# A change to a kernel

A Trainium2 kernel in raw Bass. Each change is traced through the code before it is run; then its result is given, and at the end why.

## The inputs

From the reference program:

~~~python
D_MODEL = 1024
BATCH = 1
SEQ = 1024
DEPTH = 1
DEC_BATCH = 8
DEC_SEQ = 1
PAST_LEN = 1024
PAGE_SIZE = 128
MIX_WIDTH = D_MODEL
HEAD_DIM = 64
CONV_A_WIDTH = MIX_WIDTH // 4
CONV_A_KERNEL = 31
H_DELTA = (3 * MIX_WIDTH) // (8 * HEAD_DIM)
H_FOX = (3 * MIX_WIDTH) // (8 * HEAD_DIM)
DELTA_WIDTH = H_DELTA * HEAD_DIM
FOX_WIDTH = H_FOX * HEAD_DIM
SHORT_CONV = 4
DELTA_CHUNK = 64
Q_BLOCK = 128
FORGET_BIAS_INIT = 2.0
D_FF = ((-(-8 * D_MODEL // 3) + 255) // 256) * 256
SPLITS = [
    CONV_A_WIDTH,
    2 * CONV_A_WIDTH,
    2 * CONV_A_WIDTH + 3 * DELTA_WIDTH,
    2 * CONV_A_WIDTH + 4 * DELTA_WIDTH,
    2 * CONV_A_WIDTH + 4 * DELTA_WIDTH + H_DELTA,
    2 * CONV_A_WIDTH + 4 * DELTA_WIDTH + 2 * H_DELTA,
    2 * CONV_A_WIDTH + 4 * DELTA_WIDTH + 2 * H_DELTA + 3 * FOX_WIDTH,
]
N_IN = SPLITS[-1] + H_FOX
kernel_name = 'hymba_conformer_gdn_fox_step'
~~~

The reference program's inputs, by name, type and shape:

~~~text
x_prompt: float32 [1, 1024, 1024]
x_sample: float32 [8, 1, 1024]
cache_k: float32 [1, 80, 128, 6, 64]
cache_v: float32 [1, 80, 128, 6, 64]
cache_logf: float32 [1, 80, 128, 6]
page_table: int32 [8, 8]
state_conv_a: float32 [1, 8, 30, 256]
state_conv_b: float32 [1, 8, 3, 1152]
state_delta: float32 [1, 8, 6, 64, 64]
w_in: float32 [1, 1024, 3218]
conv_a_w: float32 [1, 31, 256]
conv_a_b: float32 [1, 256]
ln_a_g: float32 [1, 256]
ln_a_b: float32 [1, 256]
conv_b_w: float32 [1, 4, 1152]
a_log: float32 [1, 6]
dt_bias: float32 [1, 6]
norm_b_g: float32 [1, 64]
f_bias: float32 [1, 6]
w_out: float32 [1, 1024, 1024]
g_pre_mix: float32 [1, 1024]
g_post_mix: float32 [1, 1024]
g_pre_ffn: float32 [1, 1024]
g_post_ffn: float32 [1, 1024]
w_gate: float32 [1, 1024, 2816]
w_up: float32 [1, 1024, 2816]
w_down: float32 [1, 2816, 1024]
~~~

## The kernel

This version passes the check below. Parts that the changes do not touch are left out, as marked.

~~~python
from contextlib import ExitStack
import concourse.bass as bass
import numpy as np
from concourse import mybir
F32 = mybir.dt.float32
F32R = mybir.dt.float32r
I32 = mybir.dt.int32
ALU = mybir.AluOpType
ACT = mybir.ActivationFunctionType
AX_X = mybir.AxisListType.X
P = 128
D = 1024
SEQ = 1024
NS = 8
T = SEQ + NS
KD = D // P
# ... lines 17 to 20 left out
HD = 64
H = 6
PAIRS = H // 2
DW = H * HD
# ... lines 25 to 29 left out
NC = SEQ // P
# ... lines 31 to 37 left out
NV = DW + 3 * H
FIRST_TILES = COL_BETA // P
QC_TILES = 2 * DW // P
NPROJ = FIRST_TILES + QC_TILES
T_A, T_GATE, T_QB, T_KB, T_VB, T_Z, T_QC, T_KC = 0, 2, 4, 7, 10, 13, 16, 19
# ... lines 43 to 53 left out
O_PROJ = O_VTOK + 9 * NV * 4 + 24
O_H = O_PROJ + NPROJ * T * 4
O_W = O_H + 2 * KD * T * 4
O_END = 229344
COLS = KD * T * 4
# ... lines 59 to 72 left out
def semaphores(nc, ctx, *names):
    got = [nc.alloc_semaphore(n) for n in names]
    ctx.own.extend(got)
    return got
def constants(nc, m):
    off = O_CONST
# ... lines 79 to 112 left out
    assert off <= O_VTOK, off
def fox_sample_tensors(nc, m):
    at = nc.alloc_sbuf_tensor_at
# ... lines 116 to 121 left out
    off = past + 288
    assert off + 192 + PAIRS * NS * 2 * 4 <= O_END
# ... lines 124 to 129 left out
def first_delta_tensors(nc, m):
    tile = [P, 2 * PAIRS, HD]
    size = 2 * PAIRS * HD * 4
    at = nc.alloc_sbuf_tensor_at
# ... lines 134 to 142 left out
    assert 5 * size <= (T_GATE - T_A) * T * 4
    m.d_far = O_W + 2 * size
    assert 2 * size <= 4096 and 2 * size <= T * 4
def output_weights(nc, m):
    at = nc.alloc_sbuf_tensor_at
    far = O_H + COLS
# ... lines 149 to 152 left out
    assert lo_at[in_first - 1] + 4096 <= O_END and lo_at[KD - 1] + 4096 <= O_H
    assert lo_at[3] + 4096 <= O_FOX
# ... lines 155 to 166 left out
def load_rows(eng, m, c, to, signal):
    for e in range(2):
        src = m.rows_dram[e, :, c].unsqueeze(0).broadcast_to([HD, 2, 2 * PAIRS * HD])
        eng.dma_start(to[e * HD:(e + 1) * HD].rearrange("p k n t -> p k (n t)"), src).then_inc(signal, 16)
# ... lines 171 to 173 left out
class RowNorm:
    def __init__(self, nc, ctx, tag, off):
        at = nc.alloc_sbuf_tensor_at
        self.sums, self.mean, self.root, self.work = [
            at(f"{tag}_{t}", [P, NC + 1], F32, offset=off + n * 64) for n, t in enumerate(("sums", "mean", "root", "work"))]
        self.squared, self.with_eps, self.rooted, self.inverted, self.chain = semaphores(
            nc, ctx, *[f"{tag}_{n}" for n in ("squared", "with_eps", "rooted", "inverted", "chain")])
        self.steps = 0
    def square(self, act, src, junk, c, n):
        act.activation(junk, src, ACT.Square, accum_out=self.sums[0:n, c:c + 1]).then_inc(self.squared, 1)
# ... lines 184 to 228 left out
        at = nc.alloc_sbuf_tensor_at
        self.raw = [at(f"{tag}_raw{s}", [P, KD, P], F32, offset=off + s * 4096) for s in range(2)]
        self.lo = [at(f"{tag}_wlo{s}", [P, KD, P], F32R, offset=off + s * 4096) for s in range(2)]
        self.hi = [at(f"{tag}_whi{s}", [P, KD, P], F32R, offset=off + 8192 + s * 4096) for s in range(2)]
        self.end = off + 16384
def load_norm_rows(nc, m, h_hi, h_lo):
# ... lines 235 to 242 stand in the diff
        w_lo = at("wv_lo", [P, KD, NV], F32R, offset=off + 2 * KD * NV * 4)
        off += 3 * KD * NV * 4
        g_rows = at("ld_g_rows", [P, D], F32, offset=off)
        x = [at(f"ld_x{s}", [P, D], F32, offset=off + 4096 + s * 4096) for s in range(4)]
# ... lines 247 to 250 left out
        assert off + 34048 <= O_H
# ... lines 252 to 254 left out
        ps_t = [ctx.enter_context(nc.psum_tensor(f"ld_ps_t{s}", [P, KD, P], F32)) for s in range(2)]
        ps = ctx.enter_context(nc.psum_tensor("ps_rows", [P, 4, 512], F32))
        (ident_in, g_in, const_in, params_in, gate_cols_in, w_hi_cut, w_lo_cut, scaled, turned, hi_done, lo_done, multiplied, copied,
         cleared, cols_turned, cols_done, warm, next_cut) = semaphores(
             nc, ctx, "ident_in", "ld_g_in", "const_in", "params_in", "wv_gate_cols_in", "wv_hi_cut", "wv_lo_cut", "ld_scaled",
# ... lines 260 to 265 stand in the diff
        HALF_D, HALF_K = D // 2, KD // 2
        w_in = semaphores(nc, ctx, *[f"wv_in{k}" for k in range(KD)])
        w = m.w_in[0].rearrange("(k p) n -> p k n", p=P)
        with nc.Block() as block:
# ... lines 270 to 276 stand in the diff
                sp.dma_start(x[0][:, 0:HALF_D], m.x_prompt[0, 0:P, 0:HALF_D]).then_inc(part_in, 16)
                sp.dma_start(x[0][:, HALF_D:D], m.x_prompt[0, 0:P, HALF_D:D]).then_inc(x_in[0], 16)
                sp.dma_start(g_rows[:], m.g_pre_mix[0:1, :].to_broadcast([P, D])).then_inc(g_in, 16)
                sp.dma_start(m.ident[:], m.tables[0]).then_inc(ident_in, 16)
                sp.dma_start(raw[:, :, DW + H:NV], w[:, :, COL_BETA:COL_QC]).then_inc(gate_cols_in, 16)
# ... lines 282 to 286 left out
                    load(c)
                for s in range(2):
                    sp.dma_start(ring.raw[s][:], w[:, :, s * P:(s + 1) * P]).then_inc(next_in[s], 16)
                sp.wait_ge(const_in, 17 * 16)
            @block.gpsimd
# ... lines 292 to 297 stand in the diff
                    pool.dma_start(rows_a[r:r + KD, :], v.rearrange("l (k p) -> (l k) p", p=P)).then_inc(params_in, 16)
                for v, r in ((m.conv_a_b, CONV_A_B), (m.ln_a_g, LN_G), (m.ln_a_b, LN_B)):
                    pool.dma_start(rows_a[r:r + 2, :], v.rearrange("l (k p) -> (l k) p", p=P)).then_inc(params_in, 16)
                pool.dma_start(rows_a[CONV_A_W:N_COLS_A, :],
                               m.conv_a_w.rearrange("l w (k p) -> (l w k) p", p=P)).then_inc(params_in, 16)
# ... lines 303 to 314 left out
                for n, t in enumerate((m.eye64, m.keep64)):
                    pool.dma_start(t[:], m.tables[9 + n, :, HD:P]).then_inc(const_in, 16)
                pool.wait_ge(cleared, 2)
# ... lines 318 to 320 left out
            def _(act):
                def square(c):
                    n = rows_of(c)
                    act.wait_ge(x_in[c % 4], 16 * (c // 4 + 1))
                    if c >= 3:
                        act.wait_ge(turned, c - 2)
                    norm.square(act, x[c % 4][0:n], xs[c % 3][0:n], c, n)
                    norm.take_root(act, c, c, n)
                def turn(c):
# ... lines 330 to 341 stand in the diff
                    act.wait_ge(w_in[k], 16)
                    act.copy(w_hi[:, k], raw[:, k]).then_inc(w_hi_cut, 1)
                act.wait_ge(part_in, 16)
                act.activation(xs[0][:, 0:HALF_D], x[0][:, 0:HALF_D], ACT.Square, accum_out=norm.work[:, 1:2]).then_inc(
                    part_squared, 1)
# ... lines 347 to 353 left out
                act.copy(h_hi[:, 0:HALF_K, tokens(0)], ps_t[0][:, 0:HALF_K]).then_inc(part_hi, 1)
                cut_high(1)
                act.wait_ge(turned, 1)
                act.copy(h_hi[:, HALF_K:KD, tokens(0)], ps_t[0][:, HALF_K:KD]).then_inc(hi_done, 1)
# ... lines 358 to 364 left out
                for c in range(1, tiles):
                    if c + 1 < tiles:
                        square(c + 1)
                    turn(c)
                    if c >= 2:
# ... lines 370 to 376 stand in the diff
                def scale(c):
                    n = rows_of(c)
                    norm.take_mean(dve, c, n)
                    norm.invert(dve, c, c, n)
                    dve.wait_ge(norm.inverted, c + 1)
                    if c == 0:
                        dve.wait_ge(g_in, 16)
                    dve.scalar_tensor_tensor(out=xs[c % 3][0:n], in0=x[c % 4][0:n], scalar=norm.factor(c, n),
                                             in1=g_rows[0:n], op0=ALU.mult, op1=ALU.mult).then_inc(scaled, 1)
                def turn(c):
                    n = rows_of(c)
# ... lines 388 to 393 stand in the diff
                dve.wait_ge(warm, 1)
                def cut_low(k):
                    dve.wait_ge(w_hi_cut, k + 1)
                    dve.tensor_tensor(w_lo[:, k], raw[:, k], w_hi[:, k].bitcast(F32), ALU.subtract).then_inc(w_lo_cut, 1)
# ... lines 398 to 405 left out
                for cols, signal in ((slice(0, HALF_D), part_scaled), (slice(HALF_D, D), scaled)):
# ... lines 407 to 410 left out
                dve.tensor_tensor(h_lo[:, 0:HALF_K, tokens(0)], ps_t[0][:, 0:HALF_K],
                                  h_hi[:, 0:HALF_K, tokens(0)].bitcast(F32), ALU.subtract).then_inc(part_lo, 1)
                cut_low(1)
                dve.wait_ge(hi_done, 1)
                dve.tensor_tensor(h_lo[:, HALF_K:KD, tokens(0)], ps_t[0][:, HALF_K:KD],
                                  h_hi[:, HALF_K:KD, tokens(0)].bitcast(F32), ALU.subtract).then_inc(lo_done, 1)
                for k in (2, 3):
                    cut_low(k)
                scale(1)
                for k in (4, 5, 6, 7):
                    cut_low(k)
                for c in range(1, tiles):
# ... lines 423 to 428 stand in the diff
                dve.tensor_copy(m.cols_a[:], ps_t[1][:, 0, 0:N_COLS_A]).then_inc(cols_done, 1)
                dve.tensor_copy(m.cols_b[:], ps_t[1][:, 1, 0:N_COLS_B]).then_inc(cols_done, 1)
            @block.tensor
            def _(pe):
                def turn(c):
                    n = rows_of(c)
                    pe.wait_ge(scaled, c + 1)
                    if c >= 2:
                        pe.wait_ge(lo_done, c - 1)
                    for k in range(KD):
                        last = pe.transpose(ps_t[c % 2][:, k, 0:n], xs[c % 3][0:n, k * P:(k + 1) * P], m.ident[0:n, 0:n])
                    last.then_inc(turned, 1)
                def multiply(c, blocks):
                    n = rows_of(c)
                    if c == 0 and blocks[-1] < HALF_K:
                        pe.wait_ge(part_lo, 1)
                    else:
                        pe.wait_ge(lo_done, c + 1)
                    if c >= 4:
                        pe.wait_ge(copied, c - 3)
                    for k in blocks:
                        if c == 0:
                            pe.wait_ge(w_lo_cut, k + 1)
                        hi, lo = h_hi[:, k, tokens(c)], h_lo[:, k, tokens(c)]
                        for i, (a, b) in enumerate(((hi, w_hi), (hi, w_lo), (lo, w_hi))):
                            last = pe.matmul(ps[0:n, c % 4, 0:NV], a, b[:, k], start=(k == 0 and i == 0),
# ... lines 455 to 460 stand in the diff
                pe.wait_ge(ident_in, 16)
                for blocks, ready, signal in ((range(HALF_K), part_scaled, part_turned),
                                              (range(HALF_K, KD), scaled, turned)):
                    pe.wait_ge(ready, 1)
                    for k in blocks:
                        last = pe.transpose(ps_t[0][:, k], xs[0][:, k * P:(k + 1) * P], m.ident[:])
                    last.then_inc(signal, 1)
                multiply(0, range(4))
                multiply(0, (4, 5))
                turn(1)
                multiply(0, (6, 7))
                for c in range(1, tiles):
                    if c + 1 < tiles:
                        turn(c + 1)
                    if c == tiles - 1:
                        pe.wait_ge(params_in, 15 * 16)
                        pe.wait_ge(lo_done, tiles - 1)
# ... lines 478 to 484 stand in the diff
        at = nc.alloc_sbuf_tensor_at
        ring, w_in = begun
        ctx.own.extend(w_in)
        w = m.w_in[0].rearrange("(k p) n -> p k n", p=P)
        order = list(range(T_Z)) + [T_QC + j for j in range(PAIRS)] + [T_KC + j for j in range(PAIRS)] + [
            T_Z + j for j in range(PAIRS)]
        N = len(order)
        column = lambda s: order[s] * P if order[s] < FIRST_TILES else COL_QC + (order[s] - FIRST_TILES) * P
# ... lines 493 to 495 left out
        chunk = lambda c: slice(c * P, (c + 1) * P) if c < NC else slice(T - P, T)
        class Place:
            def __init__(self, start, end):
                self.at, self.end = start, end
            def __call__(self, name, shape):
# ... lines 501 to 505 left out
                assert self.at <= self.end, name
# ... lines 507 to 514 left out
        in_k = Place(of_tile(T_KC), O_H)
# ... lines 516 to 532 left out
        assert in_a.at <= of_tile(T_A) + 4 * 2 * NS * (KA - 1) + 4 * NS * NPAGE * H
# ... lines 534 to 547 left out
        main = [ctx.enter_context(nc.psum_tensor(f"pc_main{s}", [P, NG, 512], F32)) for s in range(2)]
        side = [ctx.enter_context(nc.psum_tensor(f"pc_side{s}", [P, 512], F32)) for s in range(2)]
        (w_hi, w_lo, multiplied, act_out, conv_links, b_conv, b_raw, silu_done, squared, u_done, zeroed, a_conv,
         a_samples, b_samples, states_in, sum_rooted, sum_inverted, a_squared, a_eps, a_rooted,
         a_inverted, a_centred, a_scaled, filled, emptied_dve, emptied_act, chain, stored, a_stored, b_stored) = semaphores(
             nc, ctx, *["pc_" + n for n in (
                 "w_hi", "w_lo", "multiplied", "act_out", "conv_links", "b_conv", "b_raw", "silu_done", "squared", "u_done",
# ... lines 555 to 557 left out
        k_stored = semaphores(nc, ctx, *[f"pc_k_stored{b0}" for b0 in range(2)])
        args, exps, ones, logs, gates_done, later_summed, own_done, k_own_stored, gates_stored, inv_hi, head_cut = semaphores(
            nc, ctx, *["gt_" + n for n in ("args", "exps", "ones", "logs", "done", "later_summed", "own_done", "k_own_stored", "stored", "inv_hi", "head_cut")])
        cum_exps, beta_exp_done = semaphores(nc, ctx, "gt_cum_exps", "gt_beta_exp")
        (first_kept, first_argued, first_decayed, first_scaled, first_q_exp, first_qd, first_lower, first_qk, first_chosen,
         first_t_done) = semaphores(nc, ctx, *["d0_" + n for n in (
# ... lines 564 to 566 left out
        group = lambda g: slice(g * TG, (g + 1) * TG)
# ... lines 568 to 571 left out
        raw_gates = m.vtok[:, :, DW:NV]
# ... lines 573 to 600 left out
        number = {what: n for n, what in enumerate(side_work)}
# ... lines 602 to 610 left out
        with nc.Block() as block:
            @block.sync
            def _(sp):
# ... lines 614 to 619 left out
                sp.dma_start(m.o_v_p[0, 0].rearrange("(c p) h d -> p c (h d)", p=P), m.vtok[:, 0:NC, 0:DW]).then_inc(
                    stored, 16)
                sp.dma_start(m.o_v_s[0, :, 0].rearrange("b h d -> b (h d)"), m.vtok[0:NS, NC, 0:DW]).then_inc(
# ... lines 623 to 631 left out
                sp.wait_ge(multiplied, 21)
# ... lines 633 to 683 left out
            def _(pe):
                def fill(n):
# ... lines 686 to 689 left out
                    if kind == "own_v":
                        for j in range(PAIRS):
                            last = pe.transpose(bank[:, j * NS:(j + 1) * NS], m.vtok[0:NS, NC, j * P:(j + 1) * P],
# ... lines 693 to 768 left out
                    elif kind == "cums":
                        wait_emptied(pe, number["gates",])
                        for n0, table in enumerate((m.block_cumul, m.block_later, m.head_ones)):
# ... lines 772 to 780 left out
                    elif kind == "c_rows":
                        wait_emptied(pe, number["c_sum",])
                        wait_emptied(pe, number["cums",])
                        for n0, t in enumerate((neg_c[:].rearrange("p h t -> p (h t)"), m.cums[:].rearrange("p c n -> p (c n)"),
                                                m.gb[:, 1].rearrange("p c b i -> p (c b i)"))):
                            last = pe.transpose(bank[0:H * NC, n0 * P:(n0 + 1) * P], t, m.ident[:])
                    elif kind == "gram":
                        b, = what
                        wait_emptied(pe, number["spread", 2 * PAIRS - 1, NG - 1])
                        for i in range(PAIRS):
                            for e in range(2):
                                rows, cols = slice(e * HD, (e + 1) * HD), slice(b * HD, (b + 1) * HD)
# ... lines 793 to 810 left out
                for s in range(N):
                    if s > 0:
                        pe.wait_ge(w_lo, s)
                    if s >= 2:
                        wait_taken(pe, s - 2)
                    for k in range(KD):
                        for n, (a, c) in enumerate(((ring.hi, h_hi), (ring.hi, h_lo), (ring.lo, h_hi))):
# ... lines 818 to 820 left out
                        if k == KD - 1:
                            last.then_inc(multiplied, 1)
# ... lines 823 to 825 left out
            def _(act):
                def cut(s):
                    act.wait_ge(w_in[s % 2], 16 * (s // 2 + 1))
                    if s >= 2:
                        act.wait_ge(multiplied, s - 1)
                    act.copy(ring.hi[s % 2][:], ring.raw[s % 2][:]).then_inc(w_hi, 1)
                def take(s):
                    act.wait_ge(multiplied, s + 1)
                    t = order[s]
# ... lines 835 to 884 left out
                for s in range(1, N):
                    if s + 1 < N:
                        act.wait_ge(multiplied, s)
# ... lines 888 to 967 left out
            def _(dve):
# ... lines 969 to 973 left out
                def cut(s):
                    dve.wait_ge(w_hi, s)
                    dve.tensor_tensor(ring.lo[s % 2][:], ring.raw[s % 2][:], ring.hi[s % 2][:].bitcast(F32),
                                      ALU.subtract).then_inc(w_lo, 1)
# ... lines 978 to 995 left out
                def conv(s):
                    j = s - CONV[0]
                    ps, tile = main[s % 2], m.proj[:, T_QB + j]
# ... lines 999 to 1003 left out
                    dve.wait_ge(multiplied, s + 1)
                    dve.tensor_copy(raw_b[:, j], ps[:, 2, SEQ - KB + 1 - 2 * TG:TG]).then_inc(b_raw, 1)
                    link(dve.tensor_scalar(out, ps[:, :, 0:TG], w_b(j, 3), None, ALU.mult))
                    for n, tap in enumerate((2, 1, 0)):
                        back = n + 1
                        dve.scalar_tensor_tensor(out=out[:, 1:NG, 0:back], in0=ps[:, 0:NG - 1, TG - back:TG],
                                                 scalar=w_b(j, tap), in1=out[:, 1:NG, 0:back], op0=ALU.mult, op1=ALU.add)
                        link(dve.scalar_tensor_tensor(out=out[:, :, back:TG], in0=ps[:, :, 0:TG - back],
                                                      scalar=w_b(j, tap), in1=out[:, :, back:TG], op0=ALU.mult,
                                                      op1=ALU.add))
                    last = dve.scalar_tensor_tensor(out=tile[:, SEQ:T], in0=ps[:, 2, SEQ - 2 * TG:TG], scalar=w_b(j, 3),
# ... lines 1015 to 1024 left out
                def lower_inverse(g):
                    bank, n = empty("inv", g), 512 if g < 2 else NS
                    dve.wait_ge(inv_hi, g + 1)
                    cols = slice(g * 512, g * 512 + n)
# ... lines 1029 to 1065 left out
                for s in range(1, N):
# ... lines 1067 to 1092 left out
                    if s == 20:
                        for g in range(NG):
                            bank, n = empty("a_spread", g), 512 if g < 2 else NS
                            cols = slice(g * 512, g * 512 + n)
# ... lines 1097 to 1138 left out
                    elif s in (16, 17):
                        tap_some(4)
                        assert s == 16 or done[0] == 2 * KA, done
# ... lines 1142 to 1167 left out
                    if s == 21:
                        dve.wait_ge(first_scaled, 1)
                        dve.wait_ge(multiplied, s)
# ... lines 1171 to 1182 left out
def delta_rule(nc, m):
    with Phase(nc) as ctx:
        at = nc.alloc_sbuf_tensor_at
        W = 2 * PAIRS * HD
        spaces = [[O_H + KD * T * 4, O_W], [m.d_far, O_TAIL_KV], [m.d_near, O_PROJ + T_QB * T * 4]]
# ... lines 1188 to 1213 left out
        ps = ctx.enter_context(nc.psum_tensor("dl_ps", [P, 8, 512], F32))
        heads = lambda b: ps[:, b, 0:W].rearrange("p (n t) -> p n t", n=2 * PAIRS)
        stage = (4, 5)
        update, out = 6, 7
        half = lambda e: slice(e * HD, (e + 1) * HD)
# ... lines 1219 to 1225 left out
        (state_zero, keep_ready, qd_ready, diff_added, gram_done, rows_done, uw_done, ws_done, s_done,
         o_done, q_spread, q_exp_done, decay_done, u_copied, w_copied, o_copied, q_copied,
         beta_decayed, lt_done, qk_done, ke_done, kd_done, vb_done, v_new_done, s_added, keys_used,
         first_masked, tt_init, q_zeroed, q_high, q_low) = semaphores(nc, ctx, *["dl_" + n for n in names])
        slot_names = ("x_done", "tt_done", "x_copied", "t_added", "t_turned")
        x_done, tt_done, x_copied, t_added, t_turned = [
            semaphores(nc, ctx, *[f"dl_{n}{s}" for s in range(2)]) for n in slot_names]
        keys_in = semaphores(nc, ctx, *[f"dl_keys_in{p}" for p in range(3)])
        scored = semaphores(nc, ctx, *[f"dl_scored{p}" for p in range(3)])
        tokens = lambda c, n: slice(c * P + n // PAIRS * HD, c * P + n // PAIRS * HD + HD)
# ... lines 1236 to 1240 left out
        with nc.Block() as block:
# ... lines 1242 to 1263 left out
            def _(act):
# ... lines 1265 to 1268 left out
                def copy_query(c):
# ... lines 1270 to 1272 left out
                    act.copy(q_rows[:], ps[:, 2 * (c % 2) + 1, 0:DW]).then_inc(q_copied, 1)
# ... lines 1274 to 1291 left out
                def copy_out(c):
                    act.wait_ge(o_done, 2 * c + 2)
                    act.copy(m.yT[:, 2:2 + PAIRS, c * P:(c + 1) * P].rearrange("p i (b t) -> p i b t", b=2),
                             ps[:, out, 0:W].rearrange("p (b i t) -> p i b t", b=2, i=PAIRS)).then_inc(o_copied, 1)
# ... lines 1296 to 1385 left out
            def _(dve):
# ... lines 1387 to 1415 left out
                def new_values(c, b):
# ... lines 1417 to 1421 left out
                    part = ps[:, update, 0:PAIRS * HD].rearrange("p (i d) -> p i d", i=PAIRS)
                    dve.tensor_tensor(v_new[:], u[:, b * PAIRS:(b + 1) * PAIRS], part, ALU.add).then_inc(v_new_done, 1)
                def new_state(c, b):
# ... lines 1425 to 1428 left out
                    for i in range(PAIRS):
                        k = b * PAIRS + i
                        last = dve.scalar_tensor_tensor(out=m.state[:, i], in0=m.state[:, i],
                                                        scalar=m.exps[:, 2, c, k:k + 1],
                                                        in1=ps[:, update, i * HD:(i + 1) * HD], op0=ALU.mult, op1=ALU.add)
                    last.then_inc(s_added, 1)
                grams = ps[:, stage[0]:stage[1] + 1, 0:W].rearrange("p b (i k t) -> p b i k t", i=PAIRS, k=2)
# ... lines 1436 to 1508 left out
            def _(pe):
# ... lines 1510 to 1533 left out
                def spread_query(c):
                    pe.wait_ge(q_low, 1)
                    j, e = divmod(c, 2)
                    pe.matmul(ps[:, 2 * (c % 2) + 1, 0:DW], m.head_hl[:, j, e * HD:e * HD + 1].to_broadcast([P, P]),
                              q_hl[:], start=True, stop=True).then_inc(q_spread, 1)
                def gram(c):
# ... lines 1540 to 1545 left out
                    for n, e in pair_up:
                        i = n % PAIRS
                        into = ps[half(e), stage[n // PAIRS], i * P:(i + 1) * P].rearrange("p (k t) -> p k t", k=2)
                        last = pe.matmul(into, m.proj[half(e), T_KB + i, tokens(c, n)],
                                         m.proj[half(e), T_QB + i:T_KB + i + 1:T_KB - T_QB, tokens(c, n)], start=True,
                                         stop=True)
                    last.then_inc(gram_done, 1)
                def turn_rows(c):
# ... lines 1554 to 1558 left out
                    for bank, t in zip(stage, (T_KB, T_VB)):
                        for n, e in pair_up:
                            last = pe.matmul(heads(bank)[half(e), n], m.proj[half(e), t + n % PAIRS, tokens(c, n)],
# ... lines 1562 to 1574 left out
                def from_state(c, b):
# ... lines 1576 to 1580 left out
                    for i in range(PAIRS):
                        for e in range(2):
                            last = pe.matmul(ps[half(e), update, i * HD:(i + 1) * HD], neg_w[half(e), b * PAIRS + i],
# ... lines 1584 to 1593 left out
                def from_values(c, b):
                    pe.wait_ge(v_new_done, 2 * c + b + 1)
                    for i in range(PAIRS):
                        for e in range(2):
                            last = pe.matmul(ps[half(e), update, i * HD:(i + 1) * HD], kd[c % 2][half(e), b * PAIRS + i],
# ... lines 1599 to 1645 left out
def attend(nc, m):
    with Phase(nc) as ctx:
        at = nc.alloc_sbuf_tensor_at
        off = O_H + KD * T * 4
# ... lines 1650 to 1670 left out
        assert off <= O_H + KD * T * 4 + KD * D * 4 + 4096, off
# ... lines 1672 to 1674 left out
        off = shared
# ... lines 1676 to 1682 left out
        assert off <= O_TAIL_KV, off
        off = O_TAIL_KV + 2 * SEQ * 4
# ... lines 1685 to 1688 left out
        assert off <= O_FOX - 2560, off
        off = O_FOX - 2560
        hl = [put(f"hl{s}", [P, 512], F32R) for s in range(2)]
        sq_last = put("sq_last", [P, PAIRS, P])
        assert off <= O_FOX + 2 * NS * NPAGE * H * 4, off
        assert 2 * ROOM * DW * 4 == 3 * KV_BYTES
# ... lines 1695 to 1698 left out
        assert 3 * KV_BYTES + 4 * NC * P * 4 <= T_Z * T * 4
        ps = ctx.enter_context(nc.psum_tensor("at_ps", [P, 8, 512], F32))
        scores_of = lambda e: ps[:, 2 * e:2 * e + 2].rearrange("p b n -> p (b n)")
        bank_of = lambda n: ps[:, (4, 5, 7)[n % 3]]
        out = ps[:, 6, 0:P]
        half = lambda e: slice(e * HD, (e + 1) * HD)
        flat = lambda t: t.rearrange("p b g h -> p (b g h)")
        last_chunk = slice(T - P, T)
        wide = lambda g: slice(g * 512, (g + 1) * 512)
        (s_done, masked, maxed, exp_done, filled, emptied_dve, emptied_act, pv_done, y_done, p_padded, sample_mixed,
         qkv_copied, inv_done) = semaphores(
# ... lines 1710 to 1712 left out
        (states_in, ab_ready, keys_ready, logf_added, peaked, diag_done, shifted, p_done, den_summed, dx_used, decayed,
         stored, squared, small_ready, rooted, inverted, hl_zeroed, hi_done, chain, topped, den_chain, gated) = semaphores(
             nc, ctx, *["as_" + n for n in (
                 "states_in", "ab_ready", "keys_ready", "logf_added", "peaked", "diag_done", "shifted", "p_done",
                 "den_summed", "dx_used", "decayed", "stored", "squared", "small_ready", "rooted", "inverted", "hl_zeroed",
                 "hi_done", "chain", "topped", "den_chain", "gated")])
        values_in = semaphores(nc, ctx, *[f"as_values_in{s}" for s in range(2)])
        bias_in = [m.first_bias_in] + semaphores(nc, ctx, "at_bias_in1", "at_bias_in2")
# ... lines 1721 to 1757 left out
        for u, (j, i) in enumerate(units):
# ... lines 1759 to 1775 left out
        place = {w: n for n, w in enumerate(items)}
# ... lines 1777 to 1783 left out
        with nc.Block() as block:
            @block.sync
            def _(sp):
                def load_values(n):
                    s, r = PIECES[n]
                    for k, g in enumerate(PARTS[r]):
# ... lines 1790 to 1867 left out
            def _(pe):
# ... lines 1869 to 1880 left out
                def fill(n):
# ... lines 1882 to 1946 left out
                    elif kind == "inv":
                        g = what[1]
                        pe.wait_ge(inverted, 1)
                        for k, c in enumerate(range(4 * g, min(4 * g + 4, NC + 1))):
# ... lines 1951 to 1969 left out
                    elif kind == "values":
# ... lines 1971 to 1976 left out
                        for k, g in enumerate(PARTS[r]):
# ... lines 1978 to 1987 left out
                def values(u):
# ... lines 1989 to 1993 left out
                    for b in range(i + 1):
                        for e in range(2):
                            last = pe.matmul(out[half(e)], m.vtok[:, b, j * P + e * HD:j * P + (e + 1) * HD],
# ... lines 1997 to 2021 left out
            def _(act):
# ... lines 2023 to 2027 left out
                def empty(n):
# ... lines 2029 to 2040 left out
                    elif kind == "o":
                        cols = slice(SEQ + NS // 2 * what[1], SEQ + NS // 2 * (what[1] + 1))
# ... lines 2043 to 2055 left out
                def cut_high(what):
# ... lines 2057 to 2060 left out
                    if what == ("inv", 2):
                        act.copy(hl_of(what)[0:count, 0:NS], bank_of(n)[0:count, P - NS:P]).then_inc(hi_done, 1)
                    else:
                        act.copy(hl_of(what)[0:count], bank_of(n)[0:count]).then_inc(hi_done, 1)
# ... lines 2065 to 2104 left out
            def _(dve):
# ... lines 2106 to 2132 left out
                def empty(n):
# ... lines 2134 to 2174 left out
                    elif kind in HL:
                        dve.wait_ge(hi_done, hl_blocks.index(what) + 1)
# ... lines 2177 to 2239 left out
def mix_and_feed(nc, m):
    with Phase(nc) as ctx:
        at = nc.alloc_sbuf_tensor_at
        tiles = NC + 1
        chunk_at = (NC,) + tuple(range(NC))
        rows_of = lambda c: P if c < NC else NS
        tokens = lambda c: slice(c * P, c * P + rows_of(c))
        rows_at = lambda p: rows_of(chunk_at[p])
        tokens_at = lambda p: tokens(chunk_at[p])
        group = lambda g: slice(g * TG, (g + 1) * TG)
# ... lines 2250 to 2252 left out
        KH = KD // 2
        BLOCK = KH * TH * 4
        STAT = KH * P * 4
        near, next_to, mid, far = O_PROJ, O_PROJ + COLS, O_PROJ + 2 * COLS, O_H + COLS
# ... lines 2257 to 2264 left out
        y_lo = at("mo_y_lo", [P, KD, T], F32R, offset=O_H)
        h2 = at("h2", [P, KD, T], F32, offset=O_H)
        h2_lo = at("h2_lo", [P, KD, T], F32R, offset=O_H)
        o_hi, o_raw, o_lo, o_in, o_hi_cut, o_lo_cut = m.o_hi, m.o_raw, m.o_lo, m.o_in, m.o_hi_cut, m.o_lo_cut
        low, high = slice(0, KH), slice(KH, KD)
        first, second = slice(0, TH), slice(TH, T)
        own_hi = at("h2_own_hi", [P, KD, TH], F32R, offset=next_to)
        own_lo = at("h2_own_lo", [P, KD, TH], F32R, offset=next_to + 2 * BLOCK)
        t1_hi, t3_hi, t4_hi, b22_hi, t2_hi, t2_lo = [
            at(f"h2_{n}", [P, KH, TH], F32R, offset=far + k * BLOCK)
            for k, n in enumerate(("t1_hi", "t3_hi", "t4_hi", "b22_hi", "t2_hi", "t2_lo"))]
# ... lines 2276 to 2279 left out
        raw = [at(f"ff_raw{s}", [P, 2, KD, P], F32, offset=o) for s, o in enumerate((O_CONST + 512, near + 8 * STAT))]
        w_hi = [at(f"ff_w_hi{s}", [P, KH, P], F32R, offset=near + 2 * s * STAT) for s in range(4)]
        w_lo = [at(f"ff_w_lo{s}", [P, KH, P], F32R, offset=near + (2 * s + 1) * STAT) for s in range(4)]
        off = near + 8 * STAT + 8192
# ... lines 2284 to 2287 left out
        assert off + 4 * 2080 <= next_to
# ... lines 2289 to 2293 left out
        assert far + 6 * BLOCK + 8256 <= O_END and mid + 16384 + 8256 <= O_H and 512 + 8192 <= 9472
# ... lines 2295 to 2303 left out
        assert kept + 16512 <= far + 6 * BLOCK
# ... lines 2305 to 2309 left out
        blocks = [[at(f"ff_a{n}_{k}", [P, KH * P], F32, offset=o) for k, o in enumerate(offsets)]
                  for n, offsets in ((11, a11_at), (12, a12_at), (21, a21_at), (22, a22_at))]
        a11, a12, a21, a22 = blocks
        last_hi = [at(f"ff_last_hi{k}", [P, KH * P], F32R, offset=o) for k, o in enumerate(a11_at)]
        last_lo = [at(f"ff_last_lo{k}", [P, KH * P], F32R, offset=o) for k, o in enumerate(a22_at)]
        p_at = [m_at[2], m_at[3], m_at[0], m_at[1], s_at[2], s_at[3], s_at[0], s_at[1]]
        p_hi = [at(f"ff_p_hi{s}", [P, 260], F32R, offset=o) for s, o in enumerate(p_at)]
        p_raw = [at(f"ff_p_raw{s}", [P, 260], F32, offset=o + 2048) for s, o in enumerate(p_at)]
        p_lo = [at(f"ff_p_lo{s}", [P, 260], F32R, offset=o + 2048) for s, o in enumerate(p_at)]
        acc = at("ff_acc", [P, KD, T], F32, offset=O_H)
# ... lines 2320 to 2323 left out
        junk = [at(f"ff_junk{s}", [P, D], F32, offset=o) for s, o in enumerate((a21_at[8], O_VTOK))]
        ff_g = at("ff_g", [P, D], F32, offset=O_VTOK + 4096)
        ps = ctx.enter_context(nc.psum_tensor("mf_ps", [P, 8, 512], F32))
        bank = lambda b: ps[:, b]
# ... lines 2328 to 2377 left out
        (mix_g_in, ff_g_in, y_hi_cut, y_lo_cut, mixed, scaled, x1_done, h_done, turned, h2_done,
         own_hi_cut, own_lo_cut, t13_done, tail_done, t2_done, t4_done, moving_hi, moving_lo, b22_lo_cut) = semaphores(
# ... lines 2380 to 2383 left out
        x_in = semaphores(nc, ctx, *[f"mo_x_in{s}" for s in range(2)])
        x1_stored = semaphores(nc, ctx, *[f"mo_x1_stored{s}" for s in range(2)])
        early_summed = nc.alloc_semaphore("ff_early_summed")
        (sum_ready, w_hi_cut, w_lo_cut, multiplied, s1_done, u2_done, u3_done, c11_gated, c11_hidden, c22_done, c21_done,
         c12_done, gated, hidden, step_hi, step_lo, down_done, added, end_turned, end_scaled, sums_set, summed_pool,
         summed_dve, stored, t_summed, t_stored, s3_done, s2_done, s1_sum_done, s4_done, last_hi_cut, last_lo_cut, copied,
         u3_summed, c22_summed) = semaphores(
# ... lines 2391 to 2396 left out
        w_in = semaphores(nc, ctx, "ff_w_in0", "ff_w_in1")
        hid_stored = semaphores(nc, ctx, "ff_hid_stored0", "ff_hid_stored1")
        step_in = semaphores(nc, ctx, *[f"ff_step_in{s}" for s in range(4)])
        block_in = semaphores(nc, ctx, *[f"ff_block_in{s}" for s in range(8)])
        pass_in = semaphores(nc, ctx, *[f"ff_pass_in{s}" for s in range(8)])
        x1_in = semaphores(nc, ctx, *[f"ff_x1_in{c}" for c in range(tiles)])
# ... lines 2403 to 2421 left out
        with nc.Block() as block:
            @block.sync
            def _(sp):
                def load_x(p):
                    c = chunk_at[p]
                    src = m.x_prompt[0, c * P:(c + 1) * P] if c < NC else m.x_sample[:, 0]
                    sp.dma_start(x[p % 2][0:rows_of(c)], src).then_inc(x_in[p % 2], 16)
# ... lines 2429 to 2493 left out
                sp.wait_ge(multiplied, place[NF - 1, 2] + 1)
                for j in range(2, 2 + LEAD):
                    load_block(j)
                for j in range(2, STEPS):
# ... lines 2498 to 2506 left out
                    elif 46 <= j < 46 + tiles:
                        c = end_order[j - 46]
                        sp.dma_start(x1[c][0:rows_of(c)], m.x1_dram[tokens(c)]).then_inc(x1_in[c], 16)
                for t, c in enumerate(end_order):
# ... lines 2511 to 2521 left out
                    sp.dma_start(out, x1[c][0:rows_of(c)]).then_inc(stored, 16)
# ... lines 2523 to 2592 left out
            def _(act):
# ... lines 2594 to 2603 left out
                def cut_w(q):
# ... lines 2605 to 2610 left out
                    if q >= 4:
                        act.wait_ge(multiplied, q - 3)
                    act.copy(w_hi[q % 4][:], stationary(u, n)).then_inc(w_hi_cut, 1)
                def keep_first(u):
                    act.wait_ge(multiplied, place[u, 1] + 1)
# ... lines 2616 to 2618 left out
                def gate_first(u):
                    i = u // 2
                    act.wait_ge(multiplied, place[u, 2] + 1)
# ... lines 2622 to 2630 left out
                def moving_part(to, src):
                    act.copy(to, src).then_inc(moving_hi, 1)
# ... lines 2633 to 2647 left out
                def copy_first(n):
                    act.wait_ge(added, n + 1)
                    act.copy(c12(n), c11(n)).then_inc(copied, 1)
                def fifth_out(j, n):
                    act.wait_ge(down_done, 4 * j + n + 1)
                    act.copy(in_two(c22(n)), in_banks(n)).then_inc(copied, 1)
# ... lines 2654 to 2751 left out
            def _(dve):
# ... lines 2753 to 2772 left out
                def moving_part(count, to, src, hi):
                    dve.wait_ge(moving_hi, count)
                    dve.tensor_tensor(to, src, hi.bitcast(F32), ALU.subtract).then_inc(moving_lo, 1)
                def fourth(j):
                    dve.tensor_tensor(h2[:, high, j], h2[:, high, j], t2[:, :, j], ALU.subtract).then_inc(t4_done, 1)
                def second_sum(u):
                    dve.wait_ge(multiplied, place[u, 6] + 1)
# ... lines 2780 to 2783 left out
                def third_sum(u):
                    dve.wait_ge(multiplied, place[u, 7] + 1)
# ... lines 2786 to 2789 left out
                def hide_first(u):
                    i = u // 2
                    dve.wait_ge(multiplied, place[u, 2] + 1)
# ... lines 2793 to 2795 left out
                def last_sum(u, n):
                    i = u // 2
                    dve.wait_ge(multiplied, place[u, n] + 1)
# ... lines 2799 to 2855 left out
                def subtract_out(j, n):
# ... lines 2857 to 2859 left out
                    dve.tensor_tensor(part, part, ps[:, n, 0:width_of(j)], ALU.subtract).then_inc(added, 1)
                def product_out(j, n):
# ... lines 2862 to 2864 left out
                    elif product == SECOND:
                        dve.wait_ge(copied, n + 1)
# ... lines 2867 to 2869 left out
                    elif product == FIFTH:
                        dve.wait_ge(copied, KH + n + 1)
# ... lines 2872 to 3019 left out
            def _(pe):
# ... lines 3021 to 3086 left out
                def product(q):
# ... lines 3088 to 3092 left out
                    if u == 0 and n in (6, 7, 5, 4):
# ... lines 3094 to 3100 left out
                        last.then_inc(multiplied, 1)
# ... lines 3102 to 3108 left out
                    last.then_inc(multiplied, 1)
                def wait_out(j, n):
# ... lines 3111 to 3113 left out
                    elif j < WIDE:
                        if before == THIRD:
                            pe.wait_ge(copied, KH + n + 1)
# ... lines 3117 to 3187 left out
def program(nc, m):
    at = nc.alloc_sbuf_tensor_at
# ... lines 3190 to 3193 left out
    m.rows_dram = nc.dram_tensor("delta_rows", [2, 2, NC, 2 * PAIRS * HD], F32).ap()
# ... lines 3195 to 3200 left out
    m.vtok = at("vtok", [P, NC + 1, NV], F32, offset=O_VTOK)
# ... lines 3202 to 3204 left out
    h_hi = at("h_hi", [P, KD, T], F32R, offset=O_H)
    h_lo = at("h_lo", [P, KD, T], F32R, offset=O_H + COLS)
# ... lines 3207 to 3275 left out
~~~

## The check

Each version is built for the chip and then run in the instruction-level simulator with its race detector on. The run must end, and the outputs must be finite and agree with the reference within bounds. A version can fail by a data race, a semaphore race, a deadlock, NaN or inf, wrong values, a read of memory that it has not written, or a refusal by the build. The simulator fills memory that was never written with NaN and refuses most reads of bytes that still belong to an earlier tile.

## Change 1, to the kernel above

~~~diff
--- before.py
+++ after.py
@@ -235,8 +235,10 @@
     with Phase(nc) as ctx:
         at = nc.alloc_sbuf_tensor_at
         tiles = NC + 1
-        rows_of = lambda c: P if c < NC else NS
-        tokens = lambda c: slice(c * P, c * P + rows_of(c))
+        order = [*range(NC - 1), NC, NC - 1]
+        LAST = tiles - 2
+        rows_of = lambda c: P if order[c] < NC else NS
+        tokens = lambda c: slice(order[c] * P, order[c] * P + rows_of(c))
         off = O_PROJ
         raw = at("wv_raw", [P, KD, NV], F32, offset=off)
         w_hi = at("wv_hi", [P, KD, NV], F32R, offset=off + KD * NV * 4)
@@ -260,6 +262,9 @@
              "ld_turned", "ld_hi_done", "ld_lo_done", "rows_multiplied", "rows_copied", "rows_cleared", "cols_turned",
              "cols_done", "ld_warm", "ld_next_cut")
         x_in = semaphores(nc, ctx, *[f"x_in{n}" for n in range(4)])
+        summed, hi_packed, lo_packed = semaphores(nc, ctx, "ld_summed", "ld_hi_packed", "ld_lo_packed")
+        pack = at("ld_pack", [P, KD, 32 + NS], F32R, offset=off + 34048)
+        assert off + 34048 + KD * (32 + NS) * 4 <= O_H
         fill_set, part_in, part_squared, part_summed, part_scaled, part_turned, part_hi, part_lo = semaphores(
             nc, ctx, *["ld_" + n for n in ("fill_set", "part_in", "part_squared", "part_summed", "part_scaled", "part_turned",
                                            "part_hi", "part_lo")])
@@ -270,7 +275,7 @@
             @block.sync
             def _(sp):
                 def load(c):
-                    src = m.x_prompt[0, c * P:(c + 1) * P] if c < NC else m.x_sample[:, 0]
+                    src = m.x_prompt[0, tokens(c)] if order[c] < NC else m.x_sample[:, 0]
                     if c >= 4:
                         sp.wait_ge(scaled, c - 3)
                     sp.dma_start(x[c % 4][0:rows_of(c)], src).then_inc(x_in[c % 4], 16)
@@ -292,6 +297,7 @@
             def _(pool):
                 pool.memset(m.vtok[:, NC], 0.0).then_inc(cleared, 1)
                 pool.memset(m.head_wide[:], 0.0).then_inc(cleared, 1)
+                pool.memset(pack[:].bitcast(F32), 0.0).then_inc(cleared, 1)
                 pool.wait_ge(scaled, 3)
                 for v, r in ((m.g_pre_mix, G_PRE_MIX), (m.g_post_mix, G_POST_MIX), (m.g_pre_ffn, G_PRE_FFN),
                              (m.g_post_ffn, G_POST_FFN)):
@@ -330,12 +336,13 @@
                     n = rows_of(c)
                     act.wait_ge(turned, c + 1)
                     act.copy(h_hi[:, :, tokens(c)], ps_t[c % 2][:, :, 0:n]).then_inc(hi_done, 1)
+                    if c == LAST:
+                        act.wait_ge(cleared, 3)
+                        act.copy(pack[:, :, 0:NS], ps_t[c % 2][:, :, 0:n]).then_inc(hi_packed, 1)
                 def copy_rows(c):
                     n = rows_of(c)
                     act.wait_ge(multiplied, c + 1)
-                    if c == NC:
-                        act.wait_ge(cleared, 1)
-                    act.copy(m.vtok[0:n, c], ps[0:n, c % 4, 0:NV]).then_inc(copied, 1)
+                    act.copy(m.vtok[0:n, order[c]], ps[0:n, c % 4, 0:NV]).then_inc(copied, 1)
                 act.wait_ge(cols_done, 1)
                 act.activation(norm.work[:, 0:1], m.eps[:, 0:1], ACT.Sqrt).then_inc(warm, 1)
                 def cut_high(k):
@@ -370,7 +377,6 @@
                         copy_rows(c - 2)
                 act.wait_ge(next_in[0], 16)
                 act.copy(ring.hi[0][:], ring.raw[0][:]).then_inc(next_cut, 1)
-                copy_rows(tiles - 2)
                 copy_rows(tiles - 1)
             @block.vector
             def _(dve):
@@ -388,6 +394,10 @@
                     dve.wait_ge(hi_done, c + 1)
                     dve.tensor_tensor(h_lo[:, :, tokens(c)], ps_t[c % 2][:, :, 0:n], h_hi[:, :, tokens(c)].bitcast(F32),
                                       ALU.subtract).then_inc(lo_done, 1)
+                    if c == LAST:
+                        dve.wait_ge(hi_packed, 1)
+                        dve.tensor_tensor(pack[:, :, 32:32 + NS], ps_t[c % 2][:, :, 0:n], pack[:, :, 0:NS].bitcast(F32),
+                                          ALU.subtract).then_inc(lo_packed, 1)
                 dve.memset(fill[:], 1.0).then_inc(fill_set, 1)
                 for n, v in enumerate((RMS_EPS, LN_EPS, 1.0)):
                     dve.memset(m.eps[:, n:n + 1], v).then_inc(cols_done, 1)
@@ -423,6 +433,12 @@
                     if c + 1 < tiles:
                         scale(c + 1)
                     turn(c)
+                dve.wait_ge(multiplied, LAST + 1)
+                dve.wait_ge(cleared, 1)
+                dve.tensor_copy(m.vtok[0:NS, NC], ps[0:NS, LAST % 4, 0:NV]).then_inc(summed, 1)
+                dve.wait_ge(summed, 1)
+                dve.tensor_tensor(m.vtok[0:NS, NC], ps[32:32 + NS, LAST % 4, 0:NV], m.vtok[0:NS, NC], ALU.add).then_inc(
+                    summed, 1)
                 dve.wait_ge(next_cut, 1)
                 dve.tensor_tensor(ring.lo[0][:], ring.raw[0][:], ring.hi[0][:].bitcast(F32), ALU.subtract)
                 dve.wait_ge(cols_turned, 1)
@@ -455,6 +471,16 @@
                                              stop=(k == KD - 1 and i == 2))
                         if k == KD - 1:
                             last.then_inc(multiplied, 1)
+                def multiply_samples(c):
+                    pe.wait_ge(cleared, 3)
+                    pe.wait_ge(hi_packed, 1)
+                    pe.wait_ge(lo_packed, 1)
+                    pe.wait_ge(copied, c - 3)
+                    for k in range(KD):
+                        for i, b in enumerate((w_hi, w_lo)):
+                            last = pe.matmul(ps[0:32 + NS, c % 4, 0:NV], pack[:, k], b[:, k], start=(k == 0 and i == 0),
+                                             stop=(k == KD - 1 and i == 1))
+                    last.then_inc(multiplied, 1)
                 pe.wait_ge(fill_set, 1)
                 for _ in range(14):
                     pe.matmul(ps[:, 3, 0:P], fill[:], fill[:], start=True, stop=True)
@@ -478,7 +504,10 @@
                         pe.transpose(ps_t[1][:, 0, 0:N_COLS_A], rows_a[:], m.ident[0:N_COLS_A, 0:N_COLS_A])
                         pe.transpose(ps_t[1][:, 1, 0:N_COLS_B], rows_b[:], m.ident[0:N_COLS_B, 0:N_COLS_B]).then_inc(
                             cols_turned, 1)
-                    multiply(c, range(KD))
+                    if c == LAST:
+                        multiply_samples(c)
+                    else:
+                        multiply(c, range(KD))
     return ring, next_in
 def project_and_convolve(nc, m, h_hi, h_lo, begun):
     with Phase(nc) as ctx:
~~~

### Trace

1. Hunks in order.
 (a) `order = [*range(NC - 1), NC, NC - 1]`, `LAST = tiles - 2`; `rows_of` and `tokens` go through `order`.
 (b) New semaphores `summed, hi_packed, lo_packed`; new SBUF tensor `pack` [128, 8, 40] F32R at `off + 34048`.
 (c) `load` follows the order.
 (d) A third Pool memset, on `pack`, raises `cleared`.
 (e) ACT's `turn` adds a packed copy from `ps_t` at LAST. `copy_rows` writes `vtok[..., order[c]]` and loses its `cleared` wait.
 (f) ACT's `copy_rows(tiles - 2)` is gone.
 (g) DVE's `turn` adds the packed low part at LAST.
 (h) DVE forms the sample rows of `vtok` in two instructions under `summed`.
 (i) PE gains `multiply_samples`.
 (j) PE calls it at LAST.

2. Indices. With tiles = 9, order is 0..6, 8, 7 and LAST = 7. For c = 0 and c = 3 nothing moves. At c = 7 `rows_of` is 8 and `tokens` is 1024:1032. At c = 8 they are 128 and 896:1024. `load(7)` takes `x_sample[:, 0]` into `x[3][0:8]`, and `load(8)` takes `x_prompt[0, 896:1024]` into `x[0]`. Every column of `h_hi` and `h_lo` is still written once. `square`, `scale` and PE's `turn` all use position c with the same n, so the statistics column c matches its rows.

3. Space of `pack`. Is it clear of neighbours? KD*NV*4 = 8*402*4 = 12864, and three of these are 38592. Adding 34048 and 1280 gives O_PROJ + 73920. O_H is O_PROJ + 22*1032*4 = O_PROJ + 90816, so the new assert holds with 16896 bytes left. The old assert put the end of the other scratch tensors at `off + 34048`. The lines placing the norm, the ring and the fill tensor (247 to 254) are left out. The printed uses of O_W with `2 * size <= 4096` agree with a ring at O_W.

4. `cleared`. Pool raises it three times: `vtok[:, NC]`, `head_wide`, `pack`. Waits: Pool for 2, ACT and PE for 3, DVE for 1. Could the new increment satisfy the wait for 2 early? It comes third from the same engine, and the trace of counts is 1, 2, 3 along one queue; the value 3 needs all of them. DVE's wait for 1 precedes its write of `vtok[0:NS, NC]`, which replaces the wait taken from `copy_rows`. No other `copy_rows` writes column NC any more: c = 8 writes `vtok[0:128, 7]`.

5. `pack` contents. The memset covers all 40 columns. ACT writes 0:8 after `cleared` 3 and raises `hi_packed`. DVE waits `hi_packed` 1 before writing 32:40 and reading 0:8, so it also follows the memset through ACT. PE waits all three. Columns 8:32 are zeros. No unwritten byte is read. The zeros go in through a `bitcast(F32)` view; whether the build demands a rounding producer for an F32R operand is something the Trainium skill does not say, and zero is exact in either form.

6. Legality of the matmul. The stationary operand is [128, 40], the moving one [128, 402], the output `ps[0:40, 3, 0:402]`, 1608 bytes in one bank. `start` holds only at k = 0, i = 0. The Trainium skill's PSUM page says the clear covers the bank over the written quadrants, here partitions 0 to 63, so rows 0:8 and 32:40 begin fresh. Rows 0:8 hold hi·(w_hi + w_lo), rows 32:40 lo·(w_hi + w_lo). Their sum has the earlier three products and lo·w_lo besides: no loss of accuracy.

7. `copied` and `multiplied`. ACT's loop runs `copy_rows(c - 2)` for c = 2..8, thus 0..6, giving `copied` 7; the final `copy_rows(8)` gives 8. PE's waits: c = 4 needs 1, samples (c = 7) need 4, meaning bank 3 was emptied of c = 3; c = 8 needs 5, meaning bank 0 was emptied of c = 4. Nobody printed in this block needs 9. `multiplied` rises once per c, so `LAST + 1` = 8 names the sample product, and `copy_rows(8)` waits 9.

8. DVE tail. `tensor_copy` reads `ps[0:8, 3]`, raises `summed`, and a wait for 1 precedes the add, as a same-engine read after write needs. The add reads PSUM from partition 32 and SBUF from partition 0: one PSUM tensor input and one SBUF input, so neither the two-PSUM limit nor the two-SBUF-quadrant rule applies. Output and in1 are the same elements. PE is then in bank 0, so there is no collision on bank 3.

9. Progress. PE at c = 7: `turn(8)` needs `scaled` 9 and `lo_done` 7, then the samples need `lo_packed`. DVE at c = 7: `scale(8)`, then `turn(7)` needs `hi_done` 8 and `hi_packed` 1. ACT at c = 7: `square(8)`, whose `turned` 6 is past, then `turn(7)` on `turned` 8, which PE gave in its c = 6 trip. DVE's new wait for `multiplied` 8 comes after `turn(8)`, and PE reaches that product without `cols_turned`'s consumer. After its loop, ACT's `next_cut` needs only `next_in`. There is no cycle.

10. Reuse of `ps_t[1]`. PE's column transposes at c = 8 wait `lo_done` 8, which precedes the DVE's packed read. Does PE overwrite it? PE earlier in its own queue waited `lo_packed` 1 in `multiply_samples(7)`, so both packed reads are finished.

11. ACT against DVE on `ps_t[1]`. ACT's first copy raises `hi_done` 8, then ACT reads the same bank again for `pack`. DVE's `h_lo` subtraction waits only `hi_done` 8, so these two reads of one bank are unordered. The PSUM page says two engines reading one bank × quadrant at once do raise a collision on the chip. Both are reads, so no bytes change. In the order of work, DVE sits in `scale(8)`, with a 1024-wide instruction dependent on ACT's root for c = 8, while ACT goes straight from that root into the two short copies; overlap is unlikely, though not excluded. Whether the check's detector counts read with read is not shown.

12. Weighing. Values, counts and progress all close. The open place is the read-read pair of step 11: possible, not certain, and harmless to data. The riskiest new access otherwise is DVE's packed read of `ps_t[1]` before the column transposes, closed by `pe.wait_ge(lo_packed, 1)`. The forecast is a pass, with a bank conflict as the chief alternative.

Verdict before the run: it passes the check (chance of passing: 69 in 100).

### Result

The version failed with a data race.

~~~text
PsumBankConflict: PSUM bank conflict (core 0): DVE READ(ld_ps_t1) and the earlier Activation READ(ld_ps_t1) both use PSUM bank 2, partitions 0-31, and nothing orders them: the earlier instruction is Activation instruction #43 and engine DVE is only synchronized with Activation instructions through #42.
Prior Instruction I-302 : ACT TensorCopy wait:S[rows_cleared]>=3 out=[dt.float32r@ld_pack_136_set:[[320, 128], [40, 8], [1, 8]]] in=[dt.float32@ld_ps_t1_set:[[1024, 128], [128, 8], [1, 8]]]  update:S[ld_hi_packed]++1
Current Instruction I-467 : DVE TensorTensor wait:S[ld_hi_done]>=8 out=[dt.float32r@h_lo_111_set+1024:[[8256, 128], [1032, 8], [1, 8]]] in=[dt.float32@ld_ps_t1_set:[[1024, 128], [128, 8], [1, 8]], dt.float32@h_hi_110_set+1024:[[8256, 128], [1032, 8], [1, 8]]] op=AluOpType.subtract  update:S[ld_lo_done]++1
~~~

## Trying a fix

Step 11 found this pair: I-302 is ACT's `pack` copy, instruction #43, and I-467 is DVE's `h_lo` subtraction, ordered through #42 by `ld_hi_done` >= 8. DVE must wait for `hi_packed` before its first `ps_t` read at LAST; moving the existing wait up supplies that.

~~~diff
--- before.py
+++ after.py
@@ -393,8 +393,9 @@
                     n = rows_of(c)
                     dve.wait_ge(hi_done, c + 1)
+                    if c == LAST:
+                        dve.wait_ge(hi_packed, 1)
                     dve.tensor_tensor(h_lo[:, :, tokens(c)], ps_t[c % 2][:, :, 0:n], h_hi[:, :, tokens(c)].bitcast(F32),
                                       ALU.subtract).then_inc(lo_done, 1)
                     if c == LAST:
-                        dve.wait_ge(hi_packed, 1)
                         dve.tensor_tensor(pack[:, :, 32:32 + NS], ps_t[c % 2][:, :, 0:n], pack[:, :, 0:NS].bitcast(F32),
                                           ALU.subtract).then_inc(lo_packed, 1)
~~~

Both DVE reads of `ps_t[1]` at LAST now follow both ACT reads. ACT reaches `hi_packed` needing only `turned` 8 and `cleared` 3, neither of which depends on DVE's `turn(7)`, so no cycle forms. No count or space changes. Bank 3 of `ps` is read only by DVE after `multiplied` 8. What remains is a fault behind the first: a left-out wait on `copied`, or the scratch under `pack`. Chance of passing: 86 in 100.

The patched version passed the check.

The run confirms that waiting for `hi_packed` before the first DVE read cures the conflict; the patched version was not run on a chip. Raising `hi_done` at LAST on the packed copy instead, with the waits for `hi_packed` changed to waits for `hi_done` 8, would order the pair too; that was not run. The forecast's "needing only `turned` 8 and `cleared` 3" omits ACT's queue: `square(8)` comes first and needs `turned` 6 and `x_in[0]`. The waits inside its `take_root` are in left-out lines, so that no cycle forms is borne out by the run and not by the printed code alone.

## Why change 1 failed

The Trainium skill's PSUM page decides it: two engines on one bank × quadrant at once collide, reads against reads included; colliding readers mostly get wrong data and the run ends with status 1004. On a chip that needs the two to overlap in time. Before the change ACT read `ps_t` once per turn and raised `hi_done` on that read, so DVE's wait covered it.

The trace in hindsight. Step 11 found the very pair, then misjudged it. "Both are reads, so no bytes change" contradicts the PSUM page, by which colliding reads mostly return wrong data. "overlap is unlikely" replaced a missing semaphore with a guess about timing, and step 12 carried this on as "harmless to data". The printed code sufficed: the only wait in DVE's `turn` before the subtraction is `dve.wait_ge(hi_done, c + 1)`, and that increment hangs on the copy before the packed one. With nothing ordering the pair, the bank conflict, step 12's chief alternative, was the forecast to make.

Step 10 holds: PE's `lo_packed` wait covers both packed reads, in the patched version too.

To carry over. When a second access to a PSUM tile is added behind the instruction that raises the hand-over semaphore, check that the other engine's wait covers the new access; two unordered accesses to one bank and quadrant from different engines count as a conflict, even if both are reads.
